# A change to a kernel

A Trainium2 kernel in raw Bass. Each change is traced through the code before it is run; then its result is given, and at the end why.

## The inputs

From the reference program:

~~~python
D_MODEL = 1024
BATCH = 1
SEQ = 256
DEPTH = 2
DEC_BATCH = 8
DEC_SEQ = 1
PAST_LEN = 1024
PAGE_SIZE = 128
N_MIXERS = 4
GROUP_WIDTH = D_MODEL // N_MIXERS
HEAD_DIM = 64
N_GROUP_HEADS = GROUP_WIDTH // HEAD_DIM
MIX_WIDTH = N_MIXERS * GROUP_WIDTH
D_FF = ((8 * D_MODEL // 3 + 127) // 128) * 128
ROPE_THETA = 500000.0
ROPE_DIM = HEAD_DIM // 4
DILATED_PATTERNS = ((128, 1), (512, 4), (2048, 16))
WINDOW_MAX = 2048
FOX_BLOCK = 128
FORGET_BIAS_MEAN = 3.0
GDN_CHUNK = 64
CONV_W = 4
GMLP_CHUNK = 128
NORM_EPS = 1e-6
PROJ_SIZES = (GROUP_WIDTH,) * 3 + (GROUP_WIDTH,) * 3 + (N_GROUP_HEADS,) + (GROUP_WIDTH,) * 4 + (N_GROUP_HEADS,) * 2 + (GROUP_WIDTH,) * 2
PROJ_WIDTH = sum(PROJ_SIZES)
kernel_name = 'hybrid_dilated_fox_gdn_gmlp_decoder_step'
~~~

The reference program's inputs, by name, type and shape:

~~~text
x_prompt: float32 [1, 256, 1024]
x_sample: float32 [8, 1, 1024]
cache_fox_k: float32 [80, 2, 128, 4, 64]
cache_fox_v: float32 [80, 2, 128, 4, 64]
cache_fox_logf: float32 [80, 2, 128, 4]
page_table: int32 [8, 8]
state_swa_k: float32 [8, 2, 1024, 4, 64]
state_swa_v: float32 [8, 2, 1024, 4, 64]
state_gdn_s: float32 [8, 2, 4, 64, 64]
state_gdn_conv: float32 [8, 2, 3, 768]
norm_g: float32 [2, 6, 1024]
w_in: float32 [2, 1024, 3084]
w_out: float32 [2, 1024, 1024]
out_norm_g: float32 [2, 4, 4, 64]
fox_bias: float32 [2, 4]
gdn_conv_w: float32 [2, 4, 768]
gdn_a_log: float32 [2, 4]
gdn_dt_bias: float32 [2, 4]
gmlp_ws: float32 [2, 4, 128, 128]
gmlp_bs: float32 [2, 4, 128]
gmlp_norm_g: float32 [2, 256]
ffn1_gate: float32 [2, 1024, 2816]
ffn1_up: float32 [2, 1024, 2816]
ffn1_down: float32 [2, 2816, 1024]
ffn2_gate: float32 [2, 1024, 2816]
ffn2_up: float32 [2, 1024, 2816]
ffn2_down: float32 [2, 2816, 1024]
~~~

## The kernel

This version passes the check below. Parts that the changes do not touch are left out, as marked.

~~~python
from contextlib import ExitStack
import numpy as np
import concourse.bass as bass
from concourse import mybir
F32 = mybir.dt.float32
F32R = mybir.dt.float32r
I32 = mybir.dt.int32
ALU = mybir.AluOpType
ACT = mybir.ActivationFunctionType
AX = mybir.AxisListType
RMAX = bass.bass_isa.ReduceOp.max
P = 128
D = 1024
KT = D // P
# ... lines 15 to 17 left out
N = L + B
DEPTH = 2
# ... lines 20 to 41 left out
def constants():
# ... lines 43 to 92 left out
    scale = np.ones((P, 1))
    scale[0:32] = HD ** -0.5
    put("q_scale", scale)
# ... lines 96 to 99 left out
PER = {
# ... lines 101 to 105 left out
    "mm_done1": 77, "n_hi": 24, "n_ready": 24, "o_att": 2, "o_hi": 8, "o_mm": 2, "o_turned": 8, "oc_in": 16,
    "oc_mm": 2, "oms": 4, "p_exp": 16, "p_state": 4, "p_turned": 6, "pa_taken": 13, "par_in": 48, "par_taken": 3, "par_turned": 2,
    "pd_taken": 12, "prod": 16, "ptr_act": 4, "ptr_dve": 2, "pv_mm": 4, "q_in0": 64, "q_in1": 64, "q_pre": 32, "qk_act": 1,
    "qk_dve": 1, "qk_n": 2, "qk_turned": 1, "qkt": 2, "regroup": 80, "rhs1": 1, "rms": 6, "rope": 2, "row_in": 112, "row_max": 2,
    "rows": 1, "s13": 4, "s_conv": 1, "s_conv_raw": 1, "s_exp": 4, "s_max": 4, "s_max_all": 4, "s_out": 1, "s_red": 16,
    "s_silu": 1, "s_state": 1, "s_state_out": 128, "scores": 2, "sg": 1, "sk_prod": 3, "silu": 44, "silu_z": 2, "sk": 2, "sk_mm": 2,
# ... lines 112 to 118 stand in the diff
    PH = ["gu1", "dn1", "wi", "wo", "gu2", "dn2"]
    PAIRS = dict(zip(PH, [GU_P, DN_P, WI_P, WO_P, GU_P, DN_P]))
    P0 = {n: sum(PAIRS[m] for m in PH[:k]) for k, n in enumerate(PH)}
    INC = {"gu1": 2, "dn1": 1, "wi": 2, "wo": 2, "gu2": 2, "dn2": 1}
    TOTAL = {n: PAIRS[n] * INC[n] - (1 if n == "wi" else 0) for n in PH}
    M0 = {n: sum(TOTAL[m] for m in PH[:k]) for k, n in enumerate(PH)}
    FULL = ((0, 1024), (1024, 2048))
    HALVES = {"gu1": FULL, "dn1": ((0, 768), (768, 1408)), "wi": FULL, "wi_last": ((0, 256), (256, 512)),
              "wo": FULL, "gu2": FULL, "dn2": ((0, 768), (768, 1408))}
    ctx = ExitStack()
    with ctx:
# ... lines 130 to 136 left out
        x = place("x", [P, KT, N])
# ... lines 138 to 140 left out
        gains = place("gains", [P, 2, 48])
# ... lines 142 to 161 left out
        whi = [place(f"whi{s}", [P, 2048], F32R) for s in range(2)]
# ... lines 163 to 185 left out
        yt = place("yt", [P, KT, N], at=k_at)
        sq8 = place("sq8", [P, KT, N], at=k_at + 4 * KT * N)
        v_at = here[0]
        vslot = place("vslot", [P, 2, NKT, GW + 1])
        nhi = place("nhi", [P, KT, N], F32R, at=v_at)
        nlo = place("nlo", [P, KT, N], F32R, at=v_at + 4 * KT * N)
# ... lines 192 to 214 left out
        r_pre = ptr[:, 2, 0:N]
# ... lines 216 to 229 left out
        ps = ctx.enter_context(nc.psum_tensor("ps", [P, 8, 512], F32))
# ... lines 231 to 245 left out
        def S(name):
            if name not in sems:
                sems[name] = ctx.enter_context(nc.semaphore(name))
            return sems[name]
        lay = [0]
        def V(name, n, ahead=0):
            return n + PER[name] * (lay[0] + ahead)
        def gain(of, e, t):
            return gains[:, of % 2, 8 * e + t:8 * e + t + 1]
        class Chain:
            def __init__(self, eng, name):
                self.eng, self.name, self.n = eng, name, 0
            def __call__(self, ins):
                ins.then_inc(S(self.name), 1)
                self.n += 1
# ... lines 261 to 266 stand in the diff
            @blk.sync
            def _(sp):
                sp.dma_start(const[:, 0:P], io["const"][:, 0:P]).then_inc(S("id_in"), 16)
                for a in range(NT):
                    sp.dma_start(xin[:, a, :], io["x_prompt"][0, a * P:(a + 1) * P, :]).then_inc(S("x_in"), 16)
                sp.dma_start(xin[0:B, 2, :], io["x_sample"].rearrange("b t d -> (b t) d")).then_inc(S("x_in"), 16)
# ... lines 273 to 275 left out
                for l in range(DEPTH):
                    lay[0] = l
                    def load(name, s, pair, dst, src):
                        if not (isinstance(pair, int) and pair == 0 and l == 0):
                            sp.wait_ge(S(f"w_lo{s}"), V(f"w_lo{s}", 2 * pair))
                        sp.dma_start(dst, src).then_inc(S(f"w_raw{s}"), 16)
                    def wide(s, pair, w, j):
                        load("", s, pair, kt_view(raw[s][:, :], 8),
                             w.rearrange("(k p) m -> p k m", p=P)[:, :, bass.ds(j * 256, 256)])
# ... lines 285 to 288 left out
                    def dn(k, j):
                        base = P0[f"dn{k}"]
                        v = io[f"ffn{k}_down"][l].rearrange("(k p) m -> p k m", p=P)
                        for s in range(2):
                            load("", s, base + j, kt_view(raw[s][:, 0:1408], 11), v[:, 11 * s:11 * s + 11, bass.ds(j * P, P)])
# ... lines 294 to 308 left out
                    for dst, src, n in ((param12[:, 0:4], io["fox_bias"], 4), (param12[:, 4:8], io["gdn_dt_bias"], 4),
                                        (a_log[:, :], io["gdn_a_log"], 4), (gv[:, :], io["gmlp_norm_g"], GW)):
                        sp.dma_start(dst, bc(src[l], n)).then_inc(S("row_in"), 16)
# ... lines 312 to 322 left out
                    def pages(first, n):
                        for k in range(n):
                            page = sp.value_load(ptab[0:1, bass.ds(first + k, 1)], min_val=0, max_val=io["n_pool"] - 1)
                            sp.dma_start(d_logf[bass.ds(first + k, 1)], io["cache_fox_logf"][bass.ds(page, 1), l].rearrange("o p h -> o (p h)")).then_inc(S("logf_pre"), 16)
# ... lines 327 to 331 left out
                    with sp.Fori(0, DN_P) as j:
                        dn(1, j)
                        pages(j * 3 + 4 * (GU_P - 1), 3)
                    with sp.Fori(0, WI_P - 1) as j:
                        for s in range(2):
                            load("", s, P0["wi"] + j, kt_view(raw[s][:, :], 8),
                                 io["w_in"][l].rearrange("(k p) m -> p k m", p=P)[:, :, bass.ds(j * 512 + s * 256, 256)])
# ... lines 339 to 342 left out
                    sp.wait_ge(S("n_ready"), V("n_ready", 16))
                    sp.dma_start(otok[0:B * NPG, 0, 0:512], d_logf).then_inc(S("logf_in"), 16)
                    page_of = {}
                    def read_pages(b):
                        for g in range(NPG):
                            page_of[b, g] = sp.value_load(ptab[0:1, bass.ds(b * NPG + g, 1)], min_val=0, max_val=io["n_pool"] - 1)
                    def window(dst, i, b, src, sem):
                        a = io[src][b, l].rearrange("r h d -> r (h d)")
# ... lines 351 to 353 left out
                    def keys(b):
# ... lines 355 to 358 left out
                        for g in range(NPG):
                            sp.dma_start(kslot[:, i, g, :], io["cache_fox_k"][bass.ds(page_of[b, g], 1), l].rearrange("o p h d -> p (o h d)")).then_inc(S(f"k_in{i}"), 16)
                        window(kslot, i, b, "state_swa_k", S(f"k_in{i}"))
                    def vals(b):
# ... lines 363 to 365 left out
                        for g in range(NPG):
                            sp.dma_start(vslot[:, i, g, 0:GW], io["cache_fox_v"][bass.ds(page_of[b, g], 1), l].rearrange("o p h d -> p (o h d)")).then_inc(S(f"v_in{i}"), 16)
# ... lines 368 to 467 left out
                    if l + 1 < DEPTH:
# ... lines 469 to 471 left out
                    with sp.Fori(0, DN_P) as j:
                        dn(2, j)
# ... lines 474 to 479 left out
                sp.wait_ge(S("stored"), 288 * DEPTH)
            @blk.scalar
            def _(act):
                ch = Chain(act, "act_ch")
                for l in range(DEPTH):
                    lay[0] = l
                    last = lambda n: {"wi": "wi_last"}.get(n, n)
                    def hi(n, j, s, special=None, ahead=0):
                        pair = P0[n] + j
                        act.wait_ge(S(f"w_raw{s}"), V(f"w_raw{s}", 16 * (pair + 1), ahead))
                        done = M0[n] + INC[n] * j
                        if not (isinstance(done, int) and done == 0 and l + ahead == 0):
                            act.wait_ge(S(f"mm_done{s}"), V(f"mm_done{s}", done, ahead))
                        for a, b in HALVES[special or n]:
                            act.activation(whi[s][:, a:b], raw[s][:, a:b], ACT.Copy).then_inc(S(f"w_hi{s}"), 1)
                    def hi_first(n, i, ahead=0):
                        act.wait_ge(S("w_raw1"), V("w_raw1", 16 * (P0[n] + 1), ahead))
                        if M0[n] or l + ahead:
                            act.wait_ge(S("mm_done1"), V("mm_done1", M0[n], ahead))
                        act.activation(columns(whi[1], i), columns(raw[1], i), ACT.Copy).then_inc(S("w_hi1"), 1)
                    def gu_step(k, j, nxt, first=False):
                        n = f"gu{k}"
                        if first:
                            hi(*nxt, 0)
                        for f in range(2):
                            act.wait_ge(S("gate_taken"), V("gate_taken", 22 * (k - 1) + 2 * j + f + 3))
                            act.activation(s_t[:, f, :], s_t[:, f, :], ACT.Silu).then_inc(S("silu"), 1)
                        if not first:
                            hi(*nxt, 0)
                        for f in range(2):
                            act.wait_ge(S("h_full"), V("h_full", 22 * (k - 1) + 2 * j + f + 1))
# ... lines 511 to 522 stand in the diff
                            if nxt[m]:
                                hi(*nxt[m], 0, ahead=ahead * m)
# ... lines 525 to 533 stand in the diff
                    def branch_end(e, bank, nxt, ahead=0):
# ... lines 535 to 555 stand in the diff
                        pre(0)
                        hi("gu1", 0, 0)
                        for i in range(2):
                            hi_first("gu1", i)
                        act.wait_ge(S("const_in"), 48)
                    rms_of(0)
# ... lines 562 to 573 left out
                    def wi_step(j, nxt):
                        hi("wi", j + 1, 0, special=nxt)
                        hi("wi", j + 1, 1, special=nxt)
# ... lines 577 to 579 left out
                    for g in range(7):
# ... lines 581 to 584 left out
                        act.activation(tok[:, 0, 512 * g:512 * g + w], ps[:, bk, c0:c0 + w], ACT.Copy).then_inc(S("tok_act"), 1)
                        act.wait_ge(S("turned"), V("turned", 3 * g + 3))
                        act.activation(smp[:, 512 * g:512 * g + w], ps[0:B, bk + 2, c0:c0 + w], ACT.Copy).then_inc(S("tok_act"), 1)
# ... lines 588 to 590 left out
                    ch(act.activation(gate_t[:, :, :], gate_t[:, :, :], ACT.Exp, scale=-1.0))
# ... lines 592 to 597 left out
                    def softmax(m):
                        act.wait_ge(S("row_max"), V("row_max", m + 1))
                        for h in range(H):
                            for t in range(NT):
                                sl = slice(0, P) if t == 0 else slice(P, 3 * P)
                                act.activation(smx[:, h, sl], (smx if m else ps)[:, h, sl], ACT.Exp, scale=1.0 if m else HD ** -0.5, bias=small[:, 32 + 4 * t + h:33 + 4 * t + h],
                                               accum_out=small[:, 40 + 4 * t + h:41 + 4 * t + h]).then_inc(S("p_exp"), 1)
                    def probs_out(m):
                        for i, k in enumerate((0, 2)):
                            act.wait_ge(S("p_turned"), V("p_turned", 3 * m + k + 1))
                            act.activation(ptr[:, k, :], ps[:, k, :], ACT.Copy).then_inc(S("ptr_act"), 1)
# ... lines 609 to 622 left out
                    act.activation(ck[:, 0, 0:512], ps[:, 4, :], ACT.Copy).then_inc(S("ck_act"), 1)
                    act.activation(ck[:, 0, 512:896], ps[:, 5, 0:384], ACT.Copy).then_inc(S("ck_act"), 1)
# ... lines 625 to 632 left out
                    act.activation(small[0:64, 0:1], small[0:64, 0:1], ACT.Exp, scale=-0.5).then_inc(S("mix_r"), 1)
                    act.wait_ge(S("qk_turned"), V("qk_turned", 1))
                    act.activation(qkT[:, :, 0:P], ps[:, 4, :].rearrange("p (t n) -> p t n", t=4), ACT.Copy).then_inc(S("qk_act"), 1)
# ... lines 636 to 640 left out
                    act.activation(small[:, 8:24], small[:, 8:24], ACT.Exp, scale=-0.5).then_inc(S("mix_r"), 1)
                    act.wait_ge(S("mix_ss"), V("mix_ss", 3))
                    ch(act.activation(small[:, 24:27], small[:, 24:27], ACT.Ln, bias=C("eps"), scale=1.0 / GW))
                    act.activation(small[:, 24:27], small[:, 24:27], ACT.Exp, scale=-0.5).then_inc(S("mix_r"), 1)
                    act.wait_ge(S("kq_turned"), V("kq_turned", 1))
                    act.activation(kqT[:, 0:2, :, 0:P], ps[:, 4, :].rearrange("p (k a n) -> p k a n", k=2, a=2), ACT.Copy).then_inc(S("kq_act"), 1)
                    act.activation(kqT[:, 2, :, 0:P], ps[:, 5, 0:256].rearrange("p (a n) -> p a n", a=2), ACT.Copy).then_inc(S("kq_act"), 1)
                    sample_exp(1)
                    act.wait_ge(S("tt_turned"), V("tt_turned", 2))
                    for t in range(NT):
                        act.activation(tm[:, t, :], ps[:, 4 + t, :], ACT.Copy).then_inc(S("tm_act"), 1)
# ... lines 652 to 656 left out
                    for t in range(NT):
                        for k, h in enumerate((0, 1, 2, 3, 4, 5, 6, 7, 12, 13, 14, 15)):
                            ins = act.activation(sqt[:, 512 * t + 64 * (k % 8):512 * t + 64 * (k % 8) + 64] if k < 8 else ptr[:, 2, 256 * t + 64 * (k - 8):256 * t + 64 * (k - 8) + 64],
                                                 otok[:, t, h * HD:(h + 1) * HD], ACT.Square, accum_out=small[:, 64 + 16 * t + h:65 + 16 * t + h])
                    ch(ins)
                    for h in range(H):
                        ins = act.activation(sqt[0:B, h * HD:(h + 1) * HD], smp_o[:, 768 + h * HD:768 + (h + 1) * HD], ACT.Square, accum_out=small[0:B, 108 + h:109 + h])
# ... lines 664 to 666 left out
                    for k, r in enumerate(parts):
                        ins = act.activation(r, r, ACT.Ln, bias=C("eps", B if k == 2 else P), scale=1.0 / HD)
                    ch(ins)
                    for r in parts:
                        ins = act.activation(r, r, ACT.Exp, scale=-0.5)
# ... lines 672 to 675 left out
                    ch(act.activation(o_ss[:, :, 8:12], o_ss[:, :, 8:12], ACT.Ln, bias=C("eps"), scale=1.0 / HD))
                    act.activation(o_ss[:, :, 8:12], o_ss[:, :, 8:12], ACT.Exp, scale=-0.5).then_inc(S("mix_r"), 1)
# ... lines 678 to 680 left out
                    ch(act.activation(small[0:B, 104:108], small[0:B, 104:108], ACT.Ln, bias=C("eps", B), scale=1.0 / HD))
                    act.activation(small[0:B, 104:108], small[0:B, 104:108], ACT.Exp, scale=-0.5).then_inc(S("mix_r"), 1)
                    act.wait_ge(S("mix_ss"), V("mix_ss", 6))
                    ch(act.activation(small[0:B, 96:104], small[0:B, 96:104], ACT.Ln, bias=C("eps", B), scale=1.0 / HD))
                    act.activation(small[0:B, 96:104], small[0:B, 96:104], ACT.Exp, scale=-0.5).then_inc(S("mix_r"), 1)
                    hi("wo", 0, 1)
                    for t in range(KT):
                        act.wait_ge(S("o_turned"), V("o_turned", t + 1))
                        act.activation(nhi[:, t, :], ps[:, t, 0:N], ACT.Copy).then_inc(S("o_hi"), 1)
                    for j in range(WO_P):
                        nxt = ("wo", 1) if j == 0 else ("gu2", 0)
                        for s in range(2):
# ... lines 693 to 699 stand in the diff
                    branch_end(3, 3, ("gu2", 0))
                    pre(4)
                    rms_of(4)
                    gu_step(2, 0, ("gu2", 1), first=True)
                    with act.Fori(1, GU_P - 1) as j:
                        gu_step(2, j, ("gu2", j + 1))
# ... lines 706 to 709 left out
                    more = l + 1 < DEPTH
                    dn_pair(2, DN_P // 2 - 1, [("dn2", DN_P - 1), ("gu1", 0) if more else None], ahead=1)
                    if more:
                        act.wait_ge(S("gain_taken"), l + 2)
                        pre(0, ahead=1)
                for t in range(KT):
                    act.wait_ge(S("y_turned"), t + 1)
                    act.activation(xin[:, 0:2, t * P:(t + 1) * P], ps[:, t % 4, 0:L].rearrange("p (a n) -> p a n", a=2), ACT.Copy).then_inc(S("y_taken"), 1)
                    act.activation(xin[0:B, 2, t * P:(t + 1) * P], ps[0:B, t % 4, L:L + P], ACT.Copy).then_inc(S("y_taken"), 1)
            @blk.gpsimd
            def _(pool):
# ... lines 721 to 725 left out
                for l in range(DEPTH):
                    lay[0] = l
                    tt_ = pool.tensor_tensor
                    def sumsq(e):
                        pool.wait_ge(S("sq"), V("sq", 8 * e + 2))
                        ch(tt_(ss_acc[:, :], sq8[:, 0, :], sq8[:, 1, :], ALU.add))
                        tiles = KT - e % 2
                        for t in range(2, tiles):
                            pool.wait_ge(S("sq"), V("sq", 8 * e + t + 1))
                            ins = tt_(ss_acc[:, :], ss_acc[:, :], sq8[:, t, :], ALU.add)
# ... lines 736 to 746 left out
                    pool.wait_ge(S("x_new"), V("x_new", 16))
                    pool.wait_ge(S("sq"), V("sq", 24))
# ... lines 749 to 764 left out
                    ch(tt_(cv[:, 4, :], cv[:, 4, :], cv[:, 5, :], ALU.add))
                    ch(tt_(cv[:, 4, :], cv[:, 4, :], cv[:, 6, :], ALU.add))
                    tt_(acc, acc, cv[:, 4, :], ALU.add).then_inc(S("s_conv_raw"), 1)
# ... lines 768 to 808 left out
            def _(dve):
                ch = Chain(dve, "dve_ch")
                for l in range(DEPTH):
                    lay[0] = l
                    tt2, ts, stt, red = dve.tensor_tensor, dve.tensor_scalar, dve.scalar_tensor_tensor, dve.tensor_reduce
                    def lo(n, j, s, special=None, ahead=0):
                        for i, (a, b) in enumerate(HALVES[special or n]):
                            dve.wait_ge(S(f"w_hi{s}"), V(f"w_hi{s}", 2 * (P0[n] + j) + i + 1, ahead))
                            tt2(wlo[s][:, a:b], raw[s][:, a:b], whi[s][:, a:b].bitcast(F32), ALU.subtract).then_inc(S(f"w_lo{s}"), 1)
                    def lo_first(n, i, ahead=0):
                        dve.wait_ge(S("w_hi1"), V("w_hi1", 2 * P0[n] + i + 1, ahead))
                        tt2(columns(wlo[1], i), columns(raw[1], i), columns(whi[1], i).bitcast(F32), ALU.subtract).then_inc(S("w_lo1"), 1)
                    def gu_step(k, j, nxt):
                        n = f"gu{k}"
                        for f in range(2):
                            dve.wait_ge(S("mm_done0"), V("mm_done0", M0[n] + 2 * j + f + 1))
                            tt2(s_t[:, f, :], ps[:, f, 0:N], r_pre, ALU.mult).then_inc(S("gate_taken"), 1)
                        lo(*nxt, 0)
                        for f in range(2):
                            dve.wait_ge(S("mm_done1"), V("mm_done1", M0[n] + 2 * j + f + 1))
                            tt2(h_t[:, f, :], ps[:, 2 + f, 0:N], r_pre, ALU.mult).then_inc(S("up_taken"), 1)
# ... lines 830 to 833 left out
                            at = bass.ds(2 * j + f, 1)
                            tt2(hlo[:, at, :].rearrange("p o n -> p (o n)"), h_t[:, f, :],
                                hhi[:, at, :].rearrange("p o n -> p (o n)").bitcast(F32), ALU.subtract).then_inc(S("h_ready"), 1)
                        lo(*nxt, 1)
                    def rsqrt_of(e):
# ... lines 839 to 850 stand in the diff
                    def next_lo(e, t):
                        if e < 5:
                            lo_n(e + 1, t)
                        elif l + 1 < DEPTH:
                            lo_n(0, t, ahead=1)
# ... lines 856 to 862 stand in the diff
                        got = ps[:, 6, L + B:L + B + 48].rearrange("p (e t) -> p e t", e=6)
                        dve.tensor_copy(g[:, 0:5:2, :], got[:, 0:5:2, :])
                        dve.tensor_copy(g[:, 3, :], got[:, 3, :])
                        ts(g[:, 1:6:4, :], got[:, 1:6:4, :], 0.5, None, ALU.mult).then_inc(S("gain_taken"), 1)
                        dve.wait_ge(S("gain_taken"), of + 1)
                    if l == 0:
# ... lines 869 to 872 left out
                        for t in range(KT):
                            dve.wait_ge(S("x_turned"), t + 1)
                            dve.tensor_copy(x[:, t, :], ps[:, t, 0:N]).then_inc(S("x_new"), 1)
                            if t:
                                lo_n(0, t - 1)
                        lo_n(0, KT - 1)
# ... lines 879 to 903 left out
                    def wi_step(j, nxt):
                        for i in range(2):
                            dve.wait_ge(S("mm_done0"), V("mm_done0", M0["wi"] + 2 * j + i + 1))
                            tt2(proj[:, bass.ds(4 * j + i, 1), :].rearrange("p o n -> p (o n)"), ps[:, i, 0:N], r_pre, ALU.mult).then_inc(S("pa_taken"), 1)
                        lo("wi", j + 1, 0, special=nxt)
                        for i in range(2):
                            dve.wait_ge(S("mm_done1"), V("mm_done1", M0["wi"] + 2 * j + i + 1))
                            tt2(proj[:, bass.ds(4 * j + 2 + i, 1), :].rearrange("p o n -> p (o n)"), ps[:, 2 + i, 0:N], r_pre, ALU.mult).then_inc(S("pd_taken"), 1)
                        lo("wi", j + 1, 1, special=nxt)
# ... lines 913 to 916 left out
                    tt2(proj[:, NPT - 1, :], ps[:, 0, 0:N], r_pre, ALU.mult).then_inc(S("pa_taken"), 1)
# ... lines 918 to 931 left out
                    ch(tt2(gate_in[:, :, :], gate_in[:, :, :], param12[:, :].unsqueeze(1).broadcast_to([P, 3, 12]), ALU.add))
                    tt2(gate_in[:, :, :], gate_in[:, :, :], C("sign").unsqueeze(1).broadcast_to([P, 3, 12]), ALU.mult).then_inc(S("gate_dve"), 1)
                    def rope(src, parts, t, cos, sin, w):
                        a, b = src[..., 0:8], src[..., 8:16]
# ... lines 936 to 938 left out
                        if t:
                            for u in range(t):
# ... lines 941 to 946 left out
                                tt2(aa, tmp[0][:, u], tmp[1][:, u], ALU.subtract)
                                ins = tt2(bb, tmp[2][:, u], tmp[3][:, u], ALU.add)
                                if u < t - 1:
                                    ch(ins)
                        else:
# ... lines 952 to 955 left out
                            tt2(a, tmp[0], tmp[1], ALU.subtract)
                            ins = tt2(b, tmp[2], tmp[3], ALU.add)
# ... lines 958 to 962 left out
                    ch(stt(gate[:, :, :], gate_in[:, :, :], 0.0, gate_t[:, :, :], ALU.max, ALU.add))
# ... lines 964 to 969 left out
                    def conv(t):
                        src = proj[:, CT0 + t, :]
                        ch(ts(conv_t[:, t, :], src[:, 0:L], cwt[:, t, 3:4], None, ALU.mult))
                        for k in (1, 2, 3):
                            ins = stt(conv_t[:, t, k:L], src[:, 0:L - k], cwt[:, t, 3 - k:4 - k], conv_t[:, t, k:L], ALU.mult, ALU.add)
# ... lines 975 to 987 left out
                    tt2(eg[:, 2, :].rearrange("p (t k) -> p t k", t=2), tot, cg, ALU.subtract).then_inc(S("cum_sb"), 1)
# ... lines 989 to 1029 left out
                    def sample_add(b):
                        i, u = b % 2, 2 * (b // 2 % 2) + b % 2
                        dve.wait_ge(S("prod"), V("prod", 2 * b + 1))
                        red(s13[:, u, 0:NPG, :], four_(kslot[:, i, 0:NPG, :]), AX.X, ALU.add).then_inc(S("s_red"), 1)
                        dve.wait_ge(S("prod"), V("prod", 2 * b + 2))
                        red(s13[:, u, FOX_PG:FOX_PG + CACHE_T, :], four_(kslot[:, i, NPG:NKT, :]), AX.X, ALU.add).then_inc(S("s_red"), 1)
# ... lines 1036 to 1053 left out
                    def sample_shift(j):
# ... lines 1055 to 1059 left out
                        tt2(two[:, :, FOX_PG:NPAGE, :], two[:, :, FOX_PG:NPAGE, :],
                            pmax_all[:, :, 1, :].unsqueeze(2).broadcast_to([P, 2, SWA_PG, H]), ALU.subtract).then_inc(S("s13"), 1)
                    def sample_out(j):
# ... lines 1063 to 1066 left out
                        stt(oms[:, j, :], ps[0:OROWS, 7, 0:GW], den, C("head_block", OROWS), ALU.mult, ALU.mult).then_inc(S("oms"), 1)
# ... lines 1068 to 1089 left out
                    red(small[0:64, 0:1], cv[0:64, 7, :], AX.X, ALU.add).then_inc(S("mix_ss"), 1)
# ... lines 1091 to 1114 left out
                    red(small[0:B, 26:27], kb2[0:B, 0:GW], AX.X, ALU.add).then_inc(S("mix_ss"), 1)
# ... lines 1116 to 1146 left out
                    stt(smp[:, VD:VD + GW], smp[:, VD:VD + GW], small[0:B, 26:27], gv[0:B, :], ALU.mult, ALU.mult).then_inc(S("gmlp_v"), 1)
# ... lines 1148 to 1170 left out
                    tt2(h8(tt[:, :, :]), wide("ident"), h8(tt[:, :, :]), ALU.subtract).then_inc(S("tt0"), 1)
                    sample_add(4)
                    eb = small[:, 120:121]
                    def state_sum(k):
                        dve.wait_ge(S("sk_prod"), V("sk_prod", 2 * k + 1))
                        red(sk_r[:, :], skp[:, :, :].rearrange("p k v -> p v k"), AX.X, ALU.add).then_inc(S("sk"), 1)
# ... lines 1177 to 1181 left out
                    def state_new():
                        dve.wait_ge(S("sk_prod"), V("sk_prod", 2))
                        stt(state[:, :, :], state[:, :, :], eb, skp[:, :, :], ALU.mult, ALU.subtract).then_inc(S("s_state"), 1)
# ... lines 1185 to 1190 left out
                    for k, b in enumerate(LEVELS):
# ... lines 1192 to 1197 left out
                        for t in range(NT):
# ... lines 1199 to 1203 left out
                            tt2(part(tt[:, t, :], 1), part(tt[:, t, :], 1), part(ps[:, 3 * t + 2, :], 1), ALU.subtract).then_inc(S(f"lev{t}"), 1)
# ... lines 1205 to 1217 left out
                    tt2(kb_n[:, 0, :], ck[:, 1, COFF + 2 * GW:COFF + 3 * GW], kb_n[:, 0, :], ALU.subtract).then_inc(S("rhs1"), 1)
# ... lines 1219 to 1226 left out
                    def square_c(t):
                        ch(tt2(kb_n[:, 0, :], cs[:, t], cs[:, t], ALU.mult))
                        return red(ss_c[:, t], kb_n[:, 0, :].rearrange("p (h d) -> p h d", h=H), AX.X, ALU.add)
                    ch(square_c(0))
                    dve.wait_ge(S("oc_mm"), V("oc_mm", 2))
                    ch(tt2(otok[:, 1, 512:768], kb_n[:, 1, :], ps[:, 1, 0:GW], ALU.add))
                    square_c(1).then_inc(S("mix_ss"), 1)
                    for h in range(H):
                        p0 = 64 * (h % 2)
                        sl = st_s[p0:p0 + 64, h // 2, :]
                        stt(sl, sl, eg[p0:p0 + 64, 1, 4 + h:5 + h], ps[p0:p0 + 64, 2, 64 * (h // 2):64 * (h // 2) + 64], ALU.mult, ALU.add).then_inc(S("p_state"), 1)
# ... lines 1238 to 1241 left out
                    def smp_square(a, b):
                        ch(tt2(sqt[0:B, a:b], smp_o[:, a:b], smp_o[:, a:b], ALU.mult))
                        red(small[0:B, 96 + a // HD:96 + b // HD], sqt[0:B, a:b].rearrange("p (h d) -> p h d", d=HD), AX.X, ALU.add).then_inc(S("mix_ss"), 1)
# ... lines 1245 to 1254 left out
                    ch(tt2(smp_o[:, 0:512], smp_o[:, 0:512], ps[0:B, 5, :], ALU.add))
# ... lines 1256 to 1260 left out
                    for t in range(KT):
                        dve.wait_ge(S("o_hi"), V("o_hi", t + 1))
                        tt2(nlo[:, t, :], ps[:, t, 0:N], nhi[:, t, :].bitcast(F32), ALU.subtract).then_inc(S("mix_ready"), 1)
# ... lines 1264 to 1266 left out
                    lo("gu2", 0, 0)
                    lo_first("gu2", 0)
                    post(3)
                    lo_first("gu2", 1)
                    rsqrt_of(4)
                    with dve.Fori(0, GU_P - 1) as j:
                        gu_step(2, j, ("gu2", j + 1))
                    gu_step(2, GU_P - 1, ("dn2", 0))
                    if l + 1 < DEPTH:
# ... lines 1276 to 1279 left out
                    if l + 1 < DEPTH:
                        lo("gu1", 0, 0, ahead=1)
                        lo_first("gu1", 0, ahead=1)
                    post(5)
                    if l + 1 < DEPTH:
                        lo_first("gu1", 1, ahead=1)
            @blk.tensor
            def _(pe):
                for l in range(DEPTH):
                    lay[0] = l
                    mm, tr = pe.matmul, pe.transpose
                    def three(out, s, woff, hi_, lo_, first, last):
                        wh, wl = whi[s][:, woff:woff + P], wlo[s][:, woff:woff + P]
                        mm(out, wh, hi_, start=first, stop=False)
                        mm(out, wh, lo_, start=False, stop=False)
                        return mm(out, wl, hi_, start=False, stop=last)
                    def split_ready(n, j, s, part):
                        pe.wait_ge(S(f"w_lo{s}"), V(f"w_lo{s}", 2 * (P0[n] + j) + part + 1))
                    def wide_chunk(n, j, s, banks, free):
                        for i in range(2):
                            free(i)
                            for k in range(KT):
                                if i == 0 and k in (0, 4):
                                    split_ready(n, j, s, k // 4)
                                ins = three(ps[:, banks[i], 0:N], s, k * 256 + i * P, nhi[:, k, :], nlo[:, k, :], k == 0, k == KT - 1)
                            ins.then_inc(S(f"mm_done{s}"), 1)
                    def by_tile(n, sem, base):
                        for k in range(KT):
# ... lines 1308 to 1310 left out
                            for i in range(2):
                                ins = three(ps[:, i, 0:N], 0, k * 256 + i * P, nhi[:, k, :], nlo[:, k, :], k == 0, k == KT - 1)
                                if k == KT - 1:
                                    ins.then_inc(S("mm_done0"), 1)
                    def keep_busy(n):
# ... lines 1316 to 1322 stand in the diff
                            for s, i in ((0, 0), (0, 1), (1, 0)):
                                if (s, i) == (0, 0) and k in (0, 4):
                                    split_ready(n, 0, 0, k // 4)
                                if s == 1 and k == 0:
                                    split_ready(n, 0, 1, 0)
                                ins = three(ps[:, 2 * s + i, 0:N], s, k * 256 + i * P, nhi[:, k, :], nlo[:, k, :], k == 0, k == KT - 1)
                                if k == KT - 1:
# ... lines 1330 to 1332 left out
                        for k in range(KT):
                            ins = three(ps[:, 3, 0:N], 1, k * 256 + P, nhi[:, k, :], nlo[:, k, :], k == 0, k == KT - 1)
# ... lines 1335 to 1339 left out
                    def dn_pair(k, q):
                        n, e = f"dn{k}", {1: 1, 2: 5}[k]
                        for m in range(2):
                            j = 2 * q + m
                            pe.wait_ge(S("sq"), V("sq", 8 * e + j - 1))
# ... lines 1345 to 1351 left out
                    def ss(e):
                        pe.wait_ge(S("ss_acc"), V("ss_acc", e + 1))
                        ins = mm(ps[:, 7, 0:N], C("mean"), ss_acc[:, :], start=True, stop=e % 2 == 0)
                        if e % 2:
                            pe.wait_ge(S("sq"), V("sq", 8 * (e + 1)))
                            ins = mm(ps[:, 7, 0:N], C("mean"), sq8[:, KT - 1, :], start=False, stop=True)
# ... lines 1358 to 1361 left out
                    if l == 0:
# ... lines 1363 to 1365 left out
                        for t in range(KT):
# ... lines 1367 to 1398 left out
                    for s in range(2):
                        for k in range(4):
# ... lines 1401 to 1403 left out
                            ins = three(ps[:, 0, 0:N], s, k * P, nhi[:, t, :], nlo[:, t, :], t == 0, t == KT - 1)
# ... lines 1405 to 1424 left out
                    mm(dec, C("after"), lfs, start=True, stop=False)
                    v3 = lambda ap: ap.rearrange("p (q g) -> p q g", g=NPG)
                    for s in range(1, NPG):
                        mm(v3(dec)[:, :, 0:NPG - s], ones, v3(lfs)[:, :, s:NPG], start=False, stop=False, skip_group_check=True)
                    def scores(m, q, k):
                        for h in range(H):
                            p0 = 64 * (h % 2)
                            qh, kh = q(h // 2)[p0:p0 + 64], k(h // 2)[p0:p0 + 64]
                            if m == 0:
                                mm(ps[:, h, 0:3 * P], ident, C("fox_mask"), start=True, stop=False)
# ... lines 1435 to 1446 left out
                    mm(ps[:, 5, 20:24], ones, gate[:, 1, 4:8], start=True, stop=True).then_inc(S("gate_mm"), 1)
                    pe.wait_ge(S("lf_sb"), V("lf_sb", 2))
                    mm(dec, C("ones", B), own_lf, start=False, stop=True).then_inc(S("dec_mm"), 1)
# ... lines 1450 to 1493 left out
                    def spread_max(j):
                        pe.wait_ge(S("max_diag"), V("max_diag", j + 1))
                        mm(ps[:, 7, 384:400], C("ones", 16), top[:, 0:16], start=True, stop=True).then_inc(S("s_max_all"), 1)
# ... lines 1497 to 1573 left out
                    def state_mm(k):
                        pe.wait_ge(S("sk"), V("sk", k + 1))
                        mm(ps[:, 6, 0:HD], C("same_state"), sk_r[:, :], start=True, stop=True).then_inc(S("sk_mm"), 1)
# ... lines 1577 to 1655 left out
                    def free_y(j, s):
                        return lambda i: pe.wait_ge(S("sq"), V("sq", 24 + 4 * j + 2 * s + i - 3)) if j else None
# ... lines 1658 to 1672 left out
                for t in range(KT):
                    pe.wait_ge(S("x_new"), 8 + PER["x_new"] * DEPTH - KT + t + 1)
# ... lines 1675 to 1709 left out
~~~

## The check

Each version is built for the chip and then run in the instruction-level simulator with its race detector on. The run must end, and the outputs must be finite and agree with the reference within bounds. A version can fail by a data race, a semaphore race, a deadlock, NaN or inf, wrong values, a read of memory that it has not written, or a refusal by the build. The simulator fills memory that was never written with NaN and refuses most reads of bytes that still belong to an earlier tile.

## Change 1, to the kernel above

~~~diff
--- before.py
+++ after.py
@@ -112,7 +112,7 @@
     "slot_ones": 2, "slot_zero": 4, "so": 1, "so_mm": 2, "sq": 48, "ss": 6, "ss_acc": 6, "st": 1, "state_in": 288, "stored": 288,
     "tm_act": 2, "tok_act": 14, "tok_dve": 7, "tt0": 1, "tt_turned": 2, "turned": 21, "up_taken": 44, "v_in0": 704, "v_in1": 704,
     "v_n": 1, "v_new": 1, "v_own": 1, "vn": 2, "vn_mm": 2, "w_hi0": 94, "w_hi1": 94, "w_lo0": 94, "w_lo1": 94, "w_raw0": 752, "w_raw1": 752,
-    "x_new": 24, "y_copied": 24, "y_mm0": 6, "y_mm1": 6, "ys0": 6, "ys1": 6, "z_mm0": 6, "z_mm1": 6,
+    "scaled": 24, "x_kept": 24, "x_new": 24, "y_copied": 24, "y_mm0": 6, "y_mm1": 6, "ys0": 6, "ys1": 6, "z_mm0": 6, "z_mm1": 6,
 }
 def build(nc, io):
     GU_P, DN_P, WI_P, WO_P = FT // 2, KT, 7, 2
@@ -261,6 +261,8 @@
                 self.eng.wait_ge(S(self.name), self.n)
         def kt_view(ap, k):
             return ap.rearrange("p (k m) -> p k m", k=k)
+        def x_bank(t):
+            return ps[:, (4, 6, 5)[t % 3], 0:N]
         def columns(w, i):
             return kt_view(w[:, :], KT)[:, :, i * P:(i + 1) * P]
         with nc.Block() as blk:
@@ -511,12 +513,13 @@
                             act.activation(hhi[:, bass.ds(2 * j + f, 1), :].rearrange("p o n -> p (o n)"),
                                            h_t[:, f, :], ACT.Copy).then_inc(S("h_hi"), 1)
                         hi(*nxt, 1)
-                    def copy_y(t, bank):
-                        act.activation(yt[:, bass.ds(t, 1), :].rearrange("p o n -> p (o n)"), ps[:, bank, 0:N], ACT.Copy).then_inc(S("y_copied"), 1)
+                    def copy_y(e, t, bank):
+                        g = gains[:, l % 2, bass.ds(8 * e + t, 1)]
+                        act.activation(yt[:, bass.ds(t, 1), :].rearrange("p o n -> p (o n)"), ps[:, bank, 0:N], ACT.Copy, scale=g).then_inc(S("y_copied"), 1)
                     def square_y(t, bank):
                         act.activation(sq8[:, bass.ds(t, 1), :].rearrange("p o n -> p (o n)"), ps[:, bank, 0:N], ACT.Square).then_inc(S("sq"), 1)
                     def dn_pair(k, q, nxt, ahead=0):
-                        n = f"dn{k}"
+                        n, e = f"dn{k}", {1: 1, 2: 5}[k]
                         for m in range(2):
                             j = 2 * q + m
                             at_end = m == 1 and isinstance(q, int)
@@ -525,9 +528,9 @@
                             act.wait_ge(S("mm_done1"), V("mm_done1", M0[n] + j + 1))
                             if at_end:
                                 square_y(j, 4 + m)
-                                branch_end({1: 1, 2: 5}[k], 4 + m, nxt[m], ahead)
+                                branch_end(e, 4 + m, nxt[m], ahead)
                             else:
-                                copy_y(j, 4 + m)
+                                copy_y(e, j, 4 + m)
                                 square_y(j, 4 + m)
                                 if nxt[m]:
                                     hi(*nxt[m], 1, ahead=ahead * m)
@@ -535,21 +538,32 @@
                         if nxt:
                             hi_first(nxt[0], 0, ahead)
                         rms_of(e)
-                        copy_y(KT - 1, bank)
+                        copy_y(e, KT - 1, bank)
                         if nxt:
                             hi_first(nxt[0], 1, ahead)
                     def rms_of(e):
                         act.wait_ge(S("ss"), V("ss", e + 1))
-                        r = ps[:, 6, 0:N] if e % 2 else r_pre
+                        r = ps[:, 7, 0:N] if e % 2 else r_pre
                         ch(act.activation(r, ps[:, 7, 0:N], ACT.Ln, bias=C("eps")))
                         act.activation(r, r, ACT.Exp, scale=-0.5).then_inc(S("rms"), 1)
                     def load_table():
                         act.preload_act_table_set("natural_log_exp_and_others")
                     def pre(e, ahead=0):
+                        at_start = e == 0 and l + ahead == 0
+                        b = 8 * (e // 2)
+                        def square_x(t):
+                            if not at_start:
+                                act.wait_ge(S("x_kept"), V("x_kept", b + t + 1, ahead) - 8)
+                            act.activation(sq8[:, t, :], x[:, t, :], ACT.Square).then_inc(S("sq"), 1)
                         for t in range(KT):
-                            act.wait_ge(S("x_new"), V("x_new", 8 * (e // 2) + t + 1, ahead))
-                            act.activation(nhi[:, t, :], x[:, t, :], ACT.Copy, scale=gain(l + ahead, e, t)).then_inc(S("n_hi"), 1)
-                            act.activation(sq8[:, t, :], x[:, t, :], ACT.Square).then_inc(S("sq"), 1)
+                            act.wait_ge(S("x_new"), V("x_new", b + t + 1, ahead))
+                            src = x[:, t, :] if at_start else x_bank(t)
+                            act.activation(nhi[:, t, :], src, ACT.Copy, scale=gain(l + ahead, e, t)).then_inc(S("n_hi"), 1)
+                            if not at_start:
+                                act.activation(x[:, t, :], src, ACT.Copy).then_inc(S("x_kept"), 1)
+                            if t:
+                                square_x(t - 1)
+                        square_x(KT - 1)
                     if l == 0:
                         act.sem_inc(S("gate_taken"), 2)
                         act.wait_ge(S("gain_taken"), 1)
@@ -693,7 +707,7 @@
                             for i in range(2):
                                 act.wait_ge(S(f"mm_done{s}"), V(f"mm_done{s}", M0["wo"] + 2 * j + i + 1))
                                 if (j, s, i) != (WO_P - 1, 1, 1):
-                                    copy_y(4 * j + 2 * s + i, 2 * s + i)
+                                    copy_y(3, 4 * j + 2 * s + i, 2 * s + i)
                                 square_y(4 * j + 2 * s + i, 2 * s + i)
                             if (j, s) != (WO_P - 1, 1):
                                 hi(*nxt, s)
@@ -839,12 +853,25 @@
                         dve.wait_ge(S("rms"), V("rms", e + 1))
                     def post(e):
                         rsqrt_of(e)
+                        b = 8 * (e // 2)
+                        to_x = e == 5 and l + 1 == DEPTH
+                        def scaled(t):
+                            if t in (0, 2):
+                                dve.wait_ge(S("y_copied"), V("y_copied", b + (KT if t else KT - 1)))
+                            if t >= 3 and to_x:
+                                dve.wait_ge(S("x_new"), V("x_new", b + 8 + t - 2))
+                            elif t >= 3:
+                                dve.wait_ge(S("x_kept"), V("x_kept", b + t - 2))
+                                dve.wait_ge(S("n_ready"), V("n_ready", b + 8 + t - 2))
+                            tt2(x_bank(t), yt[:, t, :], ps[:, 7, 0:N], ALU.mult).then_inc(S("scaled"), 1)
+                        if l or e > 1:
+                            dve.wait_ge(S("x_kept"), V("x_kept", b))
+                        scaled(0)
                         for t in range(KT):
-                            if t in (0, KT - 1):
-                                dve.wait_ge(S("y_copied"), V("y_copied", 8 * (e // 2) + (KT if t else KT - 1)))
-                            u = ps[:, (4, 7)[t % 2], 0:N]
-                            ch(stt(u, yt[:, t, :], gain(l, e, t), ps[:, 6, 0:N], ALU.mult, ALU.mult))
-                            tt2(x[:, t, :], x[:, t, :], u, ALU.add).then_inc(S("x_new"), 1)
+                            if t + 1 < KT:
+                                scaled(t + 1)
+                            dve.wait_ge(S("scaled"), V("scaled", b + t + 1))
+                            tt2(x[:, t, :] if to_x else x_bank(t), x[:, t, :], x_bank(t), ALU.add).then_inc(S("x_new"), 1)
                             if t:
                                 next_lo(e, t - 1)
                         next_lo(e, KT - 1)
@@ -856,7 +883,11 @@
                     def lo_n(e, t, ahead=0):
                         dve.wait_ge(S("n_hi"), V("n_hi", 8 * (e // 2) + t + 1, ahead))
                         dve.wait_ge(S("x_new"), V("x_new", 8 * (e // 2) + t + 1, ahead))
-                        stt(nlo[:, t, :], x[:, t, :], gain(l + ahead, e, t), nhi[:, t, :].bitcast(F32), ALU.mult, ALU.subtract).then_inc(S("n_ready"), 1)
+                        at_start = e == 0 and l + ahead == 0
+                        src = x[:, t, :] if at_start else x_bank(t)
+                        if not at_start:
+                            dve.wait_ge(S("x_kept"), V("x_kept", 8 * (e // 2) + t + 1, ahead) - 8)
+                        stt(nlo[:, t, :], src, gain(l + ahead, e, t), nhi[:, t, :].bitcast(F32), ALU.mult, ALU.subtract).then_inc(S("n_ready"), 1)
                     def take_gains(of):
                         dve.wait_ge(S("gain_turned"), of + 1)
                         g = gains[:, of % 2, :].rearrange("p (e t) -> p e t", e=6)
@@ -1316,7 +1347,7 @@
                         for part in range(2):
                             split_ready(n, 0, 0, part)
                         for _ in range(24):
-                            mm(ps[:, 5 if n == "gu2" else 3, 0:N], whi[0][:, 0:P], whi[0][:, P:P + N], start=True, stop=True)
+                            mm(ps[:, 0, 0:N], whi[0][:, 0:P], whi[0][:, P:P + N], start=True, stop=True)
                     def first_pair(n, e):
                         for k in range(KT):
                             pe.wait_ge(S("n_ready"), V("n_ready", 8 * (e // 2) + max(k + 1, 3 if e == 0 and l == 0 else 1)))
~~~

### Trace

1. Hunks in order.
- H1: new semaphores "scaled" and "x_kept", 24 per layer.
- H2: `x_bank(t)` is PSUM bank (4,6,5)[t%3], columns 0:N.
- H3: `copy_y` takes `e` and applies the gain as `scale=g`.
- H4: `dn_pair` passes `e`.
- H5: odd `rms_of` works in place in bank 7, not bank 6; `pre` reads `x_bank(t)`, writes `nhi`, copies into `x`, increments x_kept, squares one tile late.
- H6: the wo `copy_y` uses e=3.
- H7: `post` writes the scaled branch and the new x into `x_bank(t)`; into `x` only when `to_x`.
- H8: `lo_n` reads `x_bank(t)` after x_kept.
- H9: `keep_busy` writes bank 0, not 5 or 3.

2. Counts. `pre` outside the start runs for e=2, e=4 and (0, ahead=1): 8+8+8 = 24 x_kept in layer 0, 16 in layer 1. In layer 0, pre(2) tile t gives t+1; `square_x` needs b+t+1-8 = t+1 with b=8. pre(4) gives 9..16 and needs 16+t+1-8. pre(0, ahead=1) gives 17..24 and needs 0+t+1+24-8. `lo_n` uses the same formula. In `post`, post(1) t=3 needs x_kept 1, post(3) b=8 needs 9, post(5) b=16 needs 17: always the copy of tile t-3. "scaled": three posts of 8 make 24, matching PER. No threshold exceeds the supply; layer 1 post(5) entry needs 24+16 = 40, the final total.

3. Deadlock in `post`? VectorE order for post(1): scaled(0); t=0: scaled(1), add 0; t=1: scaled(2), add 1, lo_n(2,0); t=2: scaled(3), add 2, lo_n(2,1). scaled(3) waits on x_kept 1 (ScalarE needs x_new 9, add 0, issued) and n_ready 0+8+1 = 9, which is lo_n(2,0), issued earlier. Last trip: scaled(7) needs n_ready 13, lo_n(2,4), issued at t=5. scaled(2) needs y_copied b+8, and ScalarE issues `copy_y(e, KT - 1, bank)` before `pre`. With `to_x`, scaled(3) needs x_new 16+8+1 = 25, add 0 of post(5). No cycle appears.

4. Bank rotation. Tiles 0..7 use banks 4,6,5,4,6,5,4,6. Rewriting bank 4 for tile 3 waits on x_kept and n_ready of tile 0. The ScalarE read into `nhi` precedes the x copy on that queue; the Trainium skill, "TensorE: Matmul & The Clock Gate", states the ScalarE queue is strict FIFO, and lo_n(.,0) also waited on n_hi. `lo_n` reads the bank only after x_kept, so both ScalarE reads are over. While ScalarE reads tile t, VectorE writes t+1 and t+2, which are the other two banks. The rotation is ordered.

5. Bank 5 against the last dn tile. Tile 7 sits in bank 4+m = 5; `copy_y(e, 7, 5)` follows `rms_of(e)`. scaled(2) is the first write to bank 5 and waits on y_copied b+8. scaled(0) writes bank 4, last read by copy_y and square_y of tile 6; rms(e) depends on those squares through `ss`, and y_copied b+7 is awaited. Both close. yt tiles 0 and 1 are covered by b+7, the rest by b+8.

6. Bank 7 in place. `ch(act.activation(r, ps[:, 7, 0:N], ACT.Ln...` chains into the Exp; VectorE reads after "rms". The next TensorE write is ss(e+1), after ss_acc, after sq of all eight tiles, after x_kept 7, after x_new 7, after `wait_ge(S("scaled"), b + 8)`. All reads of bank 7 are finished. The following `mm` has start=True, so the ScalarE-written data is overwritten. Each new VectorE operation has one PSUM tensor input: `tt2(x_bank, yt, ps7)`, `tt2(., x, x_bank)`, `stt(nlo, x_bank, gain, nhi)`. All PSUM writes are fp32.

7. SBUF `x`. ScalarE writes x[t] after x_new of tile t, whose add read x[t]. square_x reads after x_kept. The next post waits on x_kept b (skipped only for l=0, e=1, where x came from VectorE at the start). In the `to_x` case VectorE overwrites x[t] last read by square_x of pre(4), long ordered through sq, ss and rms. The GpSimd lines `wait_ge(x_new, 16)` and `wait_ge(sq, 24)` include sq 24, which now implies x_kept 8; what follows is left out.

8. Gains and values. `g` indexes 8e+t in slot l%2, the same entry `gain(l, e, t)` gave; square_y still reads the unscaled PSUM, so rms is unchanged. y·g·r replaces (y·g)·r, the same product. A dynamic t through `bass.ds` in a scale operand is new inside the dn loop; the Trainium skill does not say whether a register-offset pointer scalar is refused. The layer 1 gains go to the other slot, so no overlap with slot l%2.

9. Bank 6 against `take_gains`. It reads `ps[:, 6, L + B:L + B + 48]`, after TensorE transposes gains into bank 6. For layer 1 it sits in the block before post(5), on VectorE; at that time bank 6 last served tile 7 of post(3), whose lo_n ended before gu2 finished. The old code also had bank 6 written by ScalarE `rms_of`; now VectorE scaled(1) writes it, on the same engine as the copies and at other columns. The TensorE transpose line is left out.

10. Tail tiles against TensorE. After a post, ScalarE and VectorE still read banks 4 (tile 6) and 6 (tile 7) until n_ready of tile 7. `first_pair` waits on n_ready per k and uses banks 0..3; `by_tile` uses 0, 1. dn writes banks 4, 5 after gu, well past n_ready. For post(3), the wo matmuls use banks 0..3; o_turned used all eight banks earlier and VectorE consumed them with mix_ready.

11. `keep_busy` on bank 0. The move away from 5 removes a clash with x_bank(2). For gu2, bank 0 held wo tile 4 (j=1, s=0, i=0), read by copy_y then square_y. Is the write ordered? `split_ready(n, 0, 0, part)` waits on w_lo0 for gu2 pair 0. That comes from `lo("gu2", 0, 0)`, which waits on w_hi0 from `hi(*nxt, s)` at j=1, s=0, issued on ScalarE after the copy and square of banks 0 and 1. FIFO order on ScalarE closes it. For gu1 and wi, bank 0 was last read by VectorE in gu_step, finished before dn started through h_ready. The first real matmul there has start=True. In the final output, transposes into banks t%4 wait on x_new of the `to_x` adds, which write `x` directly; banks 4..6 are untouched.

12. Semaphore soundness. "scaled" has one incrementer, VectorE; "x_kept" one, ScalarE; each counts in queue order, so every wait has one meaning.

13. Weighing. Counts match, no cycle, bank reuse is guarded. The riskiest new accesses are the rewrite of a rotating bank, closed by the x_kept and n_ready waits in `scaled`, and the `keep_busy` write to bank 0, closed for gu2 through `split_ready` and ScalarE order. Residual risk: the race detector not crediting same-engine read-then-signal order, the dynamic scale operand, and the omitted gain transpose. The version should pass.

Verdict before the run: it passes the check (chance of passing: 70 in 100).

### Result

The version passed the check. It also gave the right result on a Trainium2 chip.

## Why change 1 passed

A near version failed with a data race:

~~~text
RaceCondition: Single-core race (core 0)
WRITE(ps) without proper synchronization with prior op READ(ps) which is DVE instruction #198, but this WRITE is only synchronized with DVE instructions through #195.
[cut]
~~~

From that version to this one:

~~~diff
--- before.py
+++ after.py
@@ -859,6 +859,9 @@
                             if t in (0, 2):
                                 dve.wait_ge(S("y_copied"), V("y_copied", b + (KT if t else KT - 1)))
-                            if t >= 3 and not to_x:
+                            if t >= 3 and to_x:
+                                dve.wait_ge(S("x_new"), V("x_new", b + 8 + t - 2))
+                            elif t >= 3:
                                 dve.wait_ge(S("x_kept"), V("x_kept", b + t - 2))
+                                dve.wait_ge(S("n_ready"), V("n_ready", b + 8 + t - 2))
                             tt2(x_bank(t), yt[:, t, :], ps[:, 7, 0:N], ALU.mult).then_inc(S("scaled"), 1)
                         if l or e > 1:
~~~

The change holds because every reuse of the three rotating PSUM banks is guarded. `x_bank(t)` puts tiles 0..7 in banks 4,6,5,4,6,5,4,6, so `scaled(t)` overwrites the bank of tile t-3. That bank's last reader is a VectorE instruction: the `stt` in `lo_n`, or the `ALU.add` when `to_x`. The lines that close this are `dve.wait_ge(S("n_ready"), V("n_ready", b + 8 + t - 2))` and, for `to_x`, the matching wait on `x_new`. For post(1), t=3, the first needs 9, the increment of lo_n(2,0).

The near version had only the `x_kept` wait, which covers the ScalarE copy. Its message shows WRITE(ps) synchronized with DVE instructions only through #195, while READ(ps) #198 was still uncovered. The pair that fits these numbers is scaled(3) against the `lo_n` of tile 0, as in lo_n(2,0): the latest VectorE instruction covered is add 0, through the `x_new` wait in `lo_n`, and scaled(2), add 1 and the `stt` of `lo_n` follow it, three instructions, as from #195 to #198. The message does not name the lines.

The deciding rule comes from the message read with the diff, whose added waits stand before a VectorE write: the detector does not credit VectorE program order as ordering a PSUM read before a later write; a semaphore wait or an explicit drain is required. The kernel before the change had no such `lo_n` read, since it read `x` in SBUF. Whether the near version would go wrong on a chip is not run.

The trace in hindsight. Step 4 decided it by naming the `x_kept` and `n_ready` waits on bank reuse; step 3 counted them correctly (9, 13, 25) but tested them only for deadlock, not noting that they guard a same-engine read. Step 11's "banks 4..6 are untouched" holds for the final output stage only: post(5) with `to_x` still writes `x_bank(t)` in `scaled`; only the transposes avoid them, using banks 0..3. Step 9 rested on the left-out gain transpose, step 7 on left-out GpSimd lines, step 10 partly on left-out waits in `by_tile`. The result settles the dynamic `scale=g` operand, the in-place bank 7 `rms_of`, and the `keep_busy` write to bank 0.

To carry over. When results rotate through PSUM banks in raw Bass, find the last reader of each bank before it is rewritten and check that a semaphore wait or an explicit drain covers it, even when reader and writer are both on VectorE.
